# A change to a kernel

A Trainium2 kernel in Tile. Each change is traced through the code before it is run; then its result is given, and at the end why.

## The inputs

From the reference program:

~~~python
D_MODEL = 1024
BATCH = 1
SEQ = 128
DEPTH = 1
DEC_BATCH = 1
DEC_SEQ = 512
PAST_LEN = 128
GRID_W = 64
Q_BLOCK = 128
ROPE_BASE = 10000.0
NORM_EPS = 1e-6
MASK_VALUE = -1e30
LOG_FLOOR = 1e-30
N_MOD = 6
N_BRANCH = 4
BRANCH_W = 512
D_FF = 4 * D_MODEL
HGRN_HEADS = 4
HGRN_DK = 128
HGRN_DV = 128
HGRN_CHUNK = 32
SWA_HEADS = 8
SWA_KV_HEADS = 2
SWA_HEAD_DIM = 64
SWA_WINDOW = 128
MLA_HEADS = 8
MLA_Q_RANK = 256
MLA_KV_RANK = 128
MLA_NOPE = 64
MLA_ROPE = 32
MLA_V = 64
GQA_HEADS = 8
GQA_KV_HEADS = 2
GQA_HEAD_DIM = 64
D_IN = sum(w for _, w in IN_SPLITS)
kernel_name = 'hybrid_diffusion_prefix_trunk_step'
~~~

The reference program's inputs, by name, type and shape:

~~~text
x_prompt: float32 [1, 128, 1024]
x_sample: float32 [1, 512, 1024]
state_hgrn: float32 [1, 1, 2, 4, 128, 128]
cache_swa_k: float32 [1, 1, 128, 2, 64]
cache_swa_v: float32 [1, 1, 128, 2, 64]
cache_mla_ckv: float32 [1, 1, 128, 128]
cache_mla_kr: float32 [1, 1, 128, 32]
cache_gqa_k: float32 [1, 1, 128, 2, 64]
cache_gqa_v: float32 [1, 1, 128, 2, 64]
c: float32 [1, 1024]
c_ctx: float32 [1024]
w_ada: float32 [1, 1024, 6144]
b_ada: float32 [1, 6144]
norm_mix_pre: float32 [1, 1024]
norm_mix_post: float32 [1, 1024]
norm_mlp_pre: float32 [1, 1024]
norm_mlp_post: float32 [1, 1024]
w_in: float32 [1, 1024, 8608]
hgrn_lb_fwd: float32 [1, 512]
hgrn_lb_bwd: float32 [1, 512]
hgrn_norm: float32 [1, 512]
swa_sink: float32 [1, 8]
mla_q_norm: float32 [1, 256]
mla_kv_norm: float32 [1, 128]
mla_w_uq: float32 [1, 256, 768]
mla_w_ukv: float32 [1, 128, 1024]
gqa_q_norm: float32 [1, 64]
gqa_k_norm: float32 [1, 64]
w_branch: float32 [1, 4, 512, 1024]
w_out: float32 [1, 1024, 1024]
w_mlp_in: float32 [1, 1024, 4096]
w_mlp_out: float32 [1, 4096, 1024]
~~~

## The kernel

This version passes the check below. Parts that the changes do not touch are left out, as marked.

~~~python
from contextlib import ExitStack
import numpy as np
import concourse.bass as bass
import concourse.tile as tile
from concourse import mybir
from concourse._compat import with_exitstack
from concourse.masks import make_identity
F32 = mybir.dt.float32
F32R = mybir.dt.float32r
U8 = mybir.dt.uint8
AF = mybir.ActivationFunctionType
ALU = mybir.AluOpType
AX = mybir.AxisListType
PSUM = bass.MemoryType.PSUM
D = 1024
TS = 512
TP = 128
T = TS + TP
NT = T // 128
HALF = T // 2
DFF = 4096
EPS = 1e-6
LOG_FLOOR = 1e-30
NEG = -1e30
OFF = {}
# ... lines 26 to 29 left out
    OFF[_n] = _o
    _o += _w
LEVELS = (1, 2, 4, 8, 16, 32, 64)
SLOTS = 13
WBUFS = 3
def shape_constants():
    def rope(d):
        nf = d // 4
        inv = np.float32(10000.0) ** (-np.arange(nf, dtype=np.float32) / np.float32(nf))
        t = np.arange(TS)
        ang = np.stack([(t // 64).astype(np.float32)[:, None] * inv, (t % 64).astype(np.float32)[:, None] * inv], 1)
        cos = np.cos(ang)[:, :, None, :].repeat(2, 2)
        sin = np.sin(ang)
        sin = np.stack([sin, -sin], 2)
        both = np.stack([cos.reshape(TS, d), sin.reshape(TS, d)], 1).astype(np.float32)
        return both.reshape(4, 128, 2, d).transpose(1, 0, 2, 3)
# ... lines 46 to 56 left out
def trunk(ctx, tc, I, O):
    nc = tc.nc
    V, S, G, PE = nc.vector, nc.scalar, nc.gpsimd, nc.tensor
    dma = nc.sync.dma_start
    cp = ctx.enter_context(tc.tile_pool(name="cp", bufs=1))
    sm = ctx.enter_context(tc.tile_pool(name="sm", bufs=6))
    wp = ctx.enter_context(tc.tile_pool(name="wp", bufs=WBUFS))
    bg = ctx.enter_context(tc.tile_pool(name="bg", bufs=SLOTS))
    tk = ctx.enter_context(tc.tile_pool(name="tk", bufs=4))
    mixers = ExitStack()
    mc = mixers.enter_context(tc.tile_pool(name="mc", bufs=1))
    psm = ctx.enter_context(tc.tile_pool(name="psm", bufs=2, space=PSUM))
    pss = ctx.enter_context(tc.tile_pool(name="pss", bufs=2, space=PSUM))
    pst = ctx.enter_context(tc.tile_pool(name="pst", bufs=2, space=PSUM))
    def mm_tile():
        return psm.tile([128, 512], F32, tag="mm", name="mm")
    def sc_tile():
        return pss.tile([128, 2, 512], F32, tag="sc", name="sc")
    def sc_bank():
        return sc_tile()[:, 0]
    def tp_tile():
        return pst.tile([128, 4, 128], F32, tag="tp", name="tp")
    def pv_tile():
        return pst.tile([128, 512], F32, tag="tp", name="pv")
    def big(dt, *dims, name="g"):
        n = int(np.prod(dims))
        t = bg.tile([128, 2560], dt, tag="g", name=name)[:, 0:n]
        if len(dims) == 1:
            return t
        names = "abcd"[:len(dims)]
        return t.rearrange(f"p ({' '.join(names)}) -> p {' '.join(names)}", **dict(zip(names, dims)))
    def small(n=512, name="tk"):
        return tk.tile([128, 512], F32, tag="tk", name=name)[:, 0:n]
    def f(ap):
        return ap.bitcast(F32)
    def copy_r(eng, out, src):
        if eng is G:
            G.tensor_scalar(out=out, in0=src, scalar1=1.0, scalar2=1.0, op0=ALU.mult, op1=ALU.mult)
        elif eng is S:
            S.activation(out=out, in_=src, func=AF.Copy)
        else:
            V.tensor_copy(out=out, in_=src)
    def rest(out, src, hi):
        V.tensor_tensor(out=out, in0=src, in1=f(hi), op=ALU.subtract)
    ident = cp.tile([128, 128], F32, name="ident")
    make_identity(nc, ident)
    def x_rows(tt):
        return I['x_sample'][0, tt * 128:(tt + 1) * 128, :] if tt < 4 else I['x_prompt'][0]
# ... lines 105 to 113 left out
    rope_sb = mc.tile([128, 4 * 2 * 64 + 4 * 2 * 32], F32, name="rope_sb")
    lev_sb = mc.tile([128, 5, 128], U8, name="lev_sb")
    win_sb = mc.tile([128, 2, 128], F32, name="win_sb")
# ... lines 117 to 120 left out
    vcol = cp.tile([128, 44], F32, name="vcol")
    V.tensor_copy(out=vcol, in_=vt_ps[:, 0, 0:44])
    lb = cp.tile([128, 8], F32, name="lb")
    lbr = cp.tile([128, 8], F32, name="lbr")
    oml = cp.tile([128, 8], F32, name="oml")
    V.tensor_tensor(out=lbr, in0=vcol[:, 32:40], in1=vcol[:, 32:40], op=ALU.subtract)
    S.activation(out=lb, in_=lbr, func=AF.Exp)
    V.reciprocal(out=lbr, in_=lb)
    V.tensor_tensor(out=lb, in0=lb, in1=lbr, op=ALU.mult)
    V.tensor_tensor(out=lb, in0=lb, in1=lb, op=ALU.subtract)
    V.tensor_scalar(out=oml, in0=lb, scalar1=-1.0, scalar2=1.0, op0=ALU.mult, op1=ALU.add)
    csig = cp.tile([128, 16], F32, name="csig")
    S.activation(out=csig, in_=vcol[:, 0:16], func=AF.Sigmoid)
    cpad = cp.tile([128, 8, 32], F32, name="cpad")
    V.memset(cpad, 0.0)
    for g in range(2):
        V.tensor_tensor(out=cpad[:, :, g:g + 1], in0=csig[:, g * 8:g * 8 + 8].unsqueeze(2),
                        in1=vcol[:, g * 8:g * 8 + 8].unsqueeze(2), op=ALU.mult)
    ones12 = cp.tile([1, 32], F32, name="ones12")
    V.memset(ones12, 0.0)
    V.memset(ones12[:, 0:2], 1.0)
    pow_half = cp.tile([128, 8], F32, name="pow_half")
    V.memset(pow_half, -0.5)
    def rsqrt_mean(ssq, n, w, out):
        ms = sm.tile([128, 8], F32, tag="ms", name="ms")
        V.tensor_scalar(out=ms[:, 0:n], in0=ssq, scalar1=1.0 / w, scalar2=EPS, op0=ALU.mult, op1=ALU.add)
        G.tensor_tensor(out=out, in0=ms[:, 0:n], in1=pow_half[:, 0:n], op=ALU.pow)
    modcol = cp.tile([128, 6, 8, 2], F32, name="modcol")
    modrow = cp.tile([128, 256], F32, name="modrow")
    def ada(cols, wd, load, ps, put, row):
        def step(k):
            w = load(k)
            for j in range(4):
                PE.matmul(out=ps[32 * j:32 * j + 32, :], lhsT=cpad[:, k, :], rhs=w[:, wd * j:wd * j + wd],
                          start=(k == 0), stop=False, tile_position=(0, 32 * j))
# ... lines 156 to 175 left out
        def load(k):
            if k % 4 == 0:
                load.w = big(F32, 4, 512, name="wada")
                for part in range(2):
                    c0 = 1024 * part + 256 * q
                    dma(out=load.w[:, :, 256 * part:256 * part + 256],
                        in_=I['w_ada'][0, k * 128:k * 128 + 512, c0:c0 + 256].rearrange("(k p) c -> p k c", p=128))
            return load.w[:, k % 4]
        ps = tp_tile()[:, 0]
# ... lines 185 to 187 left out
    def ada_part(part, ps, row=None):
        c0 = 1024 * part
        def load(k):
            w = wp.tile([128, 1024], F32, tag="wr", name="wada")
            dma(out=w, in_=I['w_ada'][0, k * 128:k * 128 + 128, c0:c0 + 1024])
            return w
        put = [] if row is not None else [(part, 2 * j) for j in range(4)]
        return ada([c0 + 256 * j for j in range(4)], 256, load, ps, put, row)
    side = []
    def side_steps(n):
        for _ in range(min(n, len(side))):
            side.pop(0)()
    def mcol(which):
        return modcol[:, which]
    def make_scale(s, which, gain_rows, k0, n):
        gain = vcol[:, gain_rows + k0:gain_rows + k0 + n].unsqueeze(2).to_broadcast([128, n, 2])
        V.scalar_tensor_tensor(out=s[:, k0:k0 + n], in0=mcol(which)[:, k0:k0 + n], scalar=1.0, in1=gain, op0=ALU.add,
                               op1=ALU.mult)
    def new_T(n, name):
        his = [big(F32R, 4, T, name=name + "h") for _ in range(n // 4)]
        los = [big(F32R, 4, T, name=name + "l") for _ in range(n // 4)]
        return his, los, [(his[k // 4][:, k % 4], los[k // 4][:, k % 4]) for k in range(n)]
    def to_hT(xn, tt, scale, shift, his, los, k0, n):
        g = 0 if tt < 4 else 1
        tp = tp_tile()[:, 0:n]
# ... lines 213 to 219 left out
        hi, lo = (x[k0 // 4][:, k0 % 4:k0 % 4 + n, 128 * tt:128 * tt + 128] for x in (his, los))
        copy_r(G, hi, tmp)
        rest(lo, tmp, hi)
    def wtile(rows, k0, c0, n, nk):
        raw = wp.tile([128, 1024], F32, tag="wr", name="wr")
        hi = wp.tile([128, 1024], F32R, tag="wh", name="wh")
        lo = wp.tile([128, 1024], F32R, tag="wl", name="wl")
# ... lines 227 to 237 left out
    wtile.side = 0
    def plain(w):
        def rows(k0, nk, c0, n):
            yield slice(0, 128), w[k0 * 128:(k0 + nk) * 128, c0:c0 + n].rearrange("(k p) n -> p k n", p=128)
        return rows
    def wgroup(rows, c0, n, k0=0, nk=8):
        per = min(nk, 1024 // (128 if n <= 128 else 256 if n <= 256 else 512))
        out = []
        for k in range(0, nk, per):
            hi, lo = wtile(rows, k0 + k, c0, n, per)
            out += [(hi[:, j], lo[:, j]) for j in range(per)]
        return out
    def t_block(w, m0, X, evac, halves=((0, HALF), (HALF, HALF)), m=128, bank=mm_tile):
        nk = len(w)
        for t0, tn in halves:
            ps = bank()
            for k in range(nk):
                wh, wl = w[k][0][:, m0:m0 + m], w[k][1][:, m0:m0 + m]
                a, b = X[k][0][:, t0:t0 + tn], X[k][1][:, t0:t0 + tn]
                PE.matmul(out=ps[0:m, 0:tn], lhsT=wh, rhs=a, start=(k == 0), stop=False)
                PE.matmul(out=ps[0:m, 0:tn], lhsT=wh, rhs=b, start=False, stop=False)
                PE.matmul(out=ps[0:m, 0:tn], lhsT=wl, rhs=a, start=False, stop=(k == nk - 1))
            evac(ps[0:m, 0:tn], t0, tn)
    def tok_block(w, n, X, tt, ps=None, start=True, stop=True):
        nk = len(w)
        ps = mm_tile() if ps is None else ps
        for k in range(nk):
            a, b = X[k][0][:, 128 * tt:128 * tt + 128], X[k][1][:, 128 * tt:128 * tt + 128]
            PE.matmul(out=ps[:, 0:n], lhsT=a, rhs=w[k][0], start=(start and k == 0), stop=False)
            PE.matmul(out=ps[:, 0:n], lhsT=a, rhs=w[k][1], start=False, stop=False)
            PE.matmul(out=ps[:, 0:n], lhsT=b, rhs=w[k][0], start=False, stop=(stop and k == nk - 1))
        return ps
    def tok_group(rows, c0, n, X, parts=2, ready=lambda part: None):
        a, b, c = sc_tile(), sc_tile(), mm_tile()
        banks = [a[:, 0], a[:, 1], b[:, 0], b[:, 1], c]
        nk = 8 // parts
        for part in range(parts):
            ready(part)
            w = wgroup(rows, c0, n, k0=nk * part, nk=nk)
            for tt in range(NT):
                tok_block(w, n, X[nk * part:nk * part + nk], tt, ps=banks[tt], start=(part == 0), stop=(part == parts - 1))
        return banks
    w_in = plain(I['w_in'][0])
    h_hi, h_lo, hT = new_T(8, "hT")
    xn_all = [big(F32, 2, D, name="xn01"), big(F32, 2, D, name="xn23"), big(F32, 1, D, name="xn4")]
    for tt in range(NT):
        x = xn_all[tt // 2][:, tt % 2]
        dma(out=x, in_=x_rows(tt))
        ssq = sm.tile([128, 1], F32, tag="ssq", name="ssq")
        S.activation(out=sc_tile().rearrange("p a n -> p (a n)"), in_=x, func=AF.Square, accum_out=ssq)
        r = sm.tile([128, 1], F32, tag="rstd", name="rstd")
        rsqrt_mean(ssq, 1, D, r)
        V.tensor_scalar(out=x, in0=x, scalar1=r, scalar2=None, op0=ALU.mult)
    s1 = cp.tile([128, 8, 2], F32, name="s1")
    sh1 = mcol(0)
    hV = big(F32, NT, 512, name="hV")
    def early(q):
        ada_quarter(q)
        make_scale(s1, 1, 16, 2 * q, 2)
        for tt in range(NT):
            to_hT(xn_all[tt // 2][:, tt % 2], tt, s1, sh1, h_hi, h_lo, 2 * q, 2)
    hv_ps = tok_group(w_in, OFF['hi'], 512, hT, 4, early)
    for tt in range(NT):
        S.activation(out=hV[:, tt], in_=hv_ps[tt], func=AF.Copy)
# ... lines 302 to 304 left out
    V.tensor_copy(out=lev_sb, in_=lev_f)
    dma(out=win_sb, in_=I['k_win'])
    sink_b = cp.tile([128, 8], F32, name="sink_b")
    dma(out=sink_b, in_=I['swa_sink'][0].partition_broadcast(128))
    nsink = cp.tile([128, 8], F32, name="nsink")
    V.tensor_scalar(out=nsink, in0=sink_b, scalar1=-1.0, scalar2=None, op0=ALU.mult)
    OT = {}
    def new_o(n):
        OT[n] = new_T(4, "o")[2]
    def o_evac(n, c, t0, src):
        hi, lo = (x[:, t0:t0 + 128] for x in OT[n][c])
        S.activation(out=hi, in_=src, func=AF.Copy)
        rest(lo, src, hi)
    def hgrn_project(hp):
        qa = big(F32, 4, T, name="qA")
        q = qa[:, 0:2]
        w = wgroup(w_in, OFF['hq'] + 256 * hp, 256)
        for m in range(2):
            def ev(ps, t0, tn, m=m):
                S.activation(out=q[:, m, t0:t0 + tn], in_=ps, func=AF.Sigmoid)
                V.tensor_tensor(out=q[:, m, t0:t0 + tn], in0=q[:, m, t0:t0 + tn], in1=ps, op=ALU.mult)
            t_block(w, 128 * m, hT, ev)
        fg = big(F32, 2, 2, T, name="hf")
        kk = big(F32, 2, 2, T, name="hk")
        for d, nm in enumerate(('hff', 'hfb')):
            w = wgroup(w_in, OFF[nm] + 256 * hp, 256)
            for m in range(2):
                col = 4 * d + 2 * hp + m
                def ev(ps, t0, tn, m=m, d=d):
                    S.activation(out=fg[:, d, m, t0:t0 + tn], in_=ps, func=AF.Sigmoid)
                    S.activation(out=kk[:, d, m, t0:t0 + tn], in_=ps, func=AF.Sigmoid, scale=-1.0)
                t_block(w, 128 * m, hT, ev)
                V.tensor_scalar(out=fg[:, d, m], in0=fg[:, d, m], scalar1=oml[:, col:col + 1],
                                scalar2=lb[:, col:col + 1], op0=ALU.mult, op1=ALU.add)
                G.tensor_scalar(out=kk[:, d, m], in0=kk[:, d, m], scalar1=oml[:, col:col + 1], scalar2=1.0,
                                op0=ALU.mult, op1=ALU.mult)
            V.tensor_scalar(out=fg[:, d], in0=fg[:, d], scalar1=LOG_FLOOR, scalar2=None, op0=ALU.max)
        return qa, fg, kk
    def hgrn_levels(qa, fg, kk, hx):
        fl = lambda t: t.rearrange("p m t -> p (m t)")
        q = qa[:, 0:2]
        A = fl(qa[:, 2:4]).rearrange("p (i t) -> p i t", t=128)
        QPt = hx.tile([128, 2, 2, T], F32, tag="QP", name="QP")
        QP = [QPt[:, d] for d in range(2)]
        for d in range(2):
            V.tensor_tensor(out=QP[d], in0=q, in1=fg[:, d], op=ALU.mult)
        KR = [kk[:, d] for d in range(2)]
        KS = hx.tile([128, 2048], F32, tag="St", name="KS")[:, 0:2 * T].rearrange("p (m t) -> p m t", m=2)
        G.tensor_tensor(out=KS, in0=KR[0], in1=KR[1], op=ALU.add)
        P = [[fg[:, d, m] for m in range(2)] for d in range(2)]
        for m in range(2):
            sc = sc_tile()
            L = sc.rearrange("p a (b t) -> p (a b) t", t=128)
            for c in range(5):
                PE.matmul(out=L[:, c, :], lhsT=KS[:, m, 128 * c:128 * c + 128], rhs=q[:, m, 128 * c:128 * c + 128],
                          start=True, stop=True)
            V.tensor_tensor(out=A[:, 5 * m:5 * m + 5], in0=L[:, 0:5], in1=ident.unsqueeze(1).to_broadcast([128, 5, 128]),
                            op=ALU.mult)
        for li, h in enumerate(LEVELS):
            nn = T // (2 * h)
            for m in range(2):
                sc = sc_tile()
                L = sc.rearrange("p a (b t) -> p (a b) t", t=128)
                for c in range(5):
                    if h >= 32:
                        for s0 in range(0, 128, h):
                            d = (s0 // h) % 2
                            t0 = s0 + h - 2 * h * d
                            PE.matmul(out=L[s0:s0 + h, c, t0:t0 + h], lhsT=KR[d][:, m, 128 * c + s0:128 * c + s0 + h],
                                      rhs=QP[d][:, m, 128 * c + t0:128 * c + t0 + h], start=True, stop=True,
                                      tile_position=(0, s0))
                        continue
                    for d in range(2):
                        rhs = QP[d][:, m, 128 * c:128 * c + 128].rearrange("p (n a h) -> p n a h", a=2, h=h)[:, :, 1 - d]
                        out = L[:, c].rearrange("p (n a h) -> p n a h", a=2, h=h)[:, :, 1 - d]
                        PE.matmul(out=out, lhsT=KR[d][:, m, 128 * c:128 * c + 128], rhs=rhs, start=True, stop=True)
                for d in range(2):
                    pv = P[d][m].rearrange("p (n a h) -> p n a h", a=2, h=h)[:, :, :, (h - 1) * d]
                    qv = QP[d][:, m].rearrange("p (n a h) -> p n a h", a=2, h=h)
                    kv = KR[d][:, m].rearrange("p (n a h) -> p n a h", a=2, h=h)
                    s, o = 1 - d, d
                    bc = lambda x: x.unsqueeze(2).to_broadcast([128, nn, h])
                    V.tensor_tensor(out=qv[:, :, s], in0=qv[:, :, s], in1=bc(pv[:, :, o]), op=ALU.mult)
                    G.tensor_tensor(out=kv[:, :, o], in0=kv[:, :, o], in1=bc(pv[:, :, s]), op=ALU.mult)
                    V.tensor_tensor(out=pv[:, :, d], in0=pv[:, :, 0], in1=pv[:, :, 1], op=ALU.mult)
                if h < 32:
                    V.copy_predicated(out=A[:, 5 * m:5 * m + 5], mask=lev_sb[:, li:li + 1].to_broadcast([128, 5, 128]),
                                      data=L[:, 0:5])
                    continue
                for s0 in range(0, 128, h):
                    t0 = s0 + h - 2 * h * ((s0 // h) % 2)
                    V.tensor_copy(out=A[s0:s0 + h, 5 * m:5 * m + 5, t0:t0 + h], in_=L[s0:s0 + h, 0:5, t0:t0 + h])
        return qa, A, QP, KR, P
    def hgrn_out(hp, qa, A, QP, KR, P, hV, hG, hx):
        need = {0: [0, 1, 2, 4], 1: [3, 2, 1, 4]}
        st = hx.tile([128, 4, 4, 128], F32, tag="St", name="St")
# ... lines 401 to 428 left out
        on = qa[:, 0:2].rearrange("p m t -> p (m t)").rearrange("p (i v) -> p i v", v=128)
        for cs in ((4,), (0, 1, 2, 3)):
            n = 2 * len(cs)
            po = sc_tile().rearrange("p a (i v) -> p (a i) v", v=128)[:, 0:n]
            ssq = sm.tile([128, 8], F32, tag="ssq8", name="ssq8")[:, 0:n]
# ... lines 434 to 443 left out
            r = sm.tile([128, 8], F32, tag="rs8", name="rs8")[:, 0:n]
            rsqrt_mean(ssq, n, 128, r)
            for m in range(2):
# ... lines 447 to 455 left out
                hi, lo = (x[:, t] for x in OT[0][hd])
                S.activation(out=hi, in_=src, func=AF.Copy, scale=gain)
                V.scalar_tensor_tensor(out=lo, in0=src, scalar=gain, in1=f(hi), op0=ALU.mult, op1=ALU.subtract)
    def gates(n):
        sig = [big(F32, 4, T, name="sig") for _ in range(2)]
        for kk in range(8):
            g = sig[kk // 4]
            def ev(ps, t0, tn):
                S.activation(out=g[:, kk % 4, t0:t0 + tn], in_=ps, func=AF.Copy)
            t_block(wgroup(w_in, OFF['gates'] + n * 1024 + kk * 128, 128), 0, hT, ev)
            if kk % 4 == 3:
                S.activation(out=g, in_=g, func=AF.Sigmoid)
        return sig
    with tc.tile_pool(name="hx", bufs=1) as hx:
        qfk = hgrn_project(0)
        hG = big(F32, NT, 512, name="hG")
        for c2 in range(2):
            w = wgroup(w_in, OFF['hg'] + 256 * c2, 256)
            for tt in range(NT):
                ps = tok_block(w, 256, hT, tt)
                g = hG[:, tt, 256 * c2:256 * c2 + 256]
                S.activation(out=g, in_=ps[:, 0:256], func=AF.Sigmoid)
                V.tensor_tensor(out=g, in0=g, in1=ps[:, 0:256], op=ALU.mult)
        OT[0] = []
        lev = hgrn_levels(*qfk, hx)
        qfk = hgrn_project(1)
        hgrn_out(0, *lev, hV, hG, hx)
        sig0 = gates(0)
        with tc.high_priority():
            lev = hgrn_levels(*qfk, hx)
            hgrn_out(1, *lev, hV, hG, hx)
    at = mixers.enter_context(tc.tile_pool(name="at", bufs=2))
    def rope(x, n, d, tt, table, out, perm=False):
        cos = table[:, tt, 0].unsqueeze(1).to_broadcast([128, n, d])
        sin = table[:, tt, 1].unsqueeze(1).to_broadcast([128, n, d])
        t2 = small(n * d, name="rt")
        xv = x.rearrange("p (n d) -> p n d", d=d)
        G.tensor_tensor(out=t2.rearrange("p (n d) -> p n d", d=d), in0=xv, in1=sin, op=ALU.mult)
        V.tensor_tensor(out=out.rearrange("p (n d) -> p n d", d=d), in0=xv, in1=cos, op=ALU.mult)
        nf = d // 4
        ov = out.rearrange("p (a h f) -> p a h f", h=2, f=nf)
        tv = t2.rearrange("p (a h f) -> p a h f", h=2, f=nf)
        for h in range(2):
            V.tensor_tensor(out=ov[:, :, h], in0=ov[:, :, h], in1=tv[:, :, 1 - h], op=ALU.add)
    def q_evac(src, Q, hs, t0, tn, scale):
        for a in range(2):
            q_split(src, Q[a][:, hs, t0:t0 + tn], a, scale)
    def q_split(src, Qa, a, scale):
        r, o = slice(64 * a, 64 * a + 64), slice(64 - 64 * a, 128 - 64 * a)
        S.activation(out=Qa[r], in_=src[r], func=AF.Copy, scale=scale)
        V.scalar_tensor_tensor(out=Qa[o], in0=src[r], scalar=scale, in1=f(Qa[r]), op0=ALU.mult, op1=ALU.subtract)
    def k_evac(src, K, k0, kn):
        for a in range(2):
            r, o = slice(64 * a, 64 * a + 64), slice(64 - 64 * a, 128 - 64 * a)
            hi = K[r, a, k0:k0 + kn]
            S.activation(out=hi, in_=src[r], func=AF.Copy)
            copy_r(G, K[o, a, k0:k0 + kn], f(hi))
            rest(K[r, 2, k0:k0 + kn], src[r], hi)
    def unit(n, c, heads, qt, nk, score, pv_mm, sink=False, bands=None):
        negm = sm.tile([128, 2], F32, tag="negm", name="negm")
        den = sm.tile([128, 2], F32, tag="den", name="den")
        rden = sm.tile([128, 2], F32, tag="rden", name="rden")
        Pt = at.tile([128, 2, 640], F32, tag="P", name="P")
        W = nk * 128
        def weigh(i):
            G.tensor_scalar(out=Pt[:, i, 0:W], in0=Pt[:, i, 0:W], scalar1=rden[:, i:i + 1], scalar2=1.0,
                            op0=ALU.mult, op1=ALU.mult)
# ... lines 523 to 532 left out
        else:
# ... lines 534 to 551 left out
            if sink:
                es = sm.tile([128, 2], F32, tag="es", name="es")
# ... lines 554 to 559 left out
        PT = at.tile([128, 5, 2, 128], F32, tag="PT", name="PT")
        for j, kt in enumerate(range(0, nk, 2)):
# ... lines 562 to 566 left out
            if j % 2 == 0:
                S.activation(out=PT[:, kt:kt + kn], in_=tp[:, 0:kn], func=AF.Copy)
            else:
                V.tensor_copy(out=PT[:, kt:kt + kn], in_=tp[:, 0:kn])
        o = pv_tile()
        for kt in range(nk):
            for a in range(2):
                pv_mm(o[64 * a:64 * a + 64, 0:128], a, kt, PT[:, kt, a], kt == 0, kt == nk - 1)
        o_evac(n, c, 128 * qt, o[:, 0:128])
    def gqa_like(n, qn, kn, ck, cv, ok, ov_, norm):
        new_o(n)
        Q = [big(F32R, 4, T, name=f"Q{a}") for a in range(2)]
        K = big(F32R, 3, T + 128, name="K")
        Vt = mc.tile([128, 6, 128], F32, tag="Vt", name="Vt")
        ctxk = small(128, name="ctxk")
        dma(out=ctxk, in_=ck.rearrange("t k d -> t (k d)"))
        dma(out=Vt[:, 0], in_=cv.rearrange("t k d -> t (k d)"))
        def keys_T(src, k0):
            tp = tp_tile()
            PE.transpose(out=tp[:, 0], in_=src, identity=ident)
            k_evac(tp[:, 0], K, k0, 128)
        keys_T(ctxk, 0)
        wk = wgroup(w_in, OFF[kn], 256)
        for tt in range(NT):
            ps = tok_block(wk, 256, hT, tt, sc_bank())
            key0 = 128 * (tt + 1)
            S.activation(out=Vt[:, tt + 1], in_=ps[:, 128:256], func=AF.Copy)
            if tt == 4:
                dma(out=ov_, in_=Vt[:, 5])
            keys_T(prepare(tt, ps, 2, norm and norm[1], ok), key0)
        def q_cols(c0, j2):
            def rows(k0, nk, _, n):
                src = I['w_in'][0, k0 * 128:(k0 + nk) * 128, c0:c0 + 512].rearrange(
                    "(k p) (a j d) -> p k j a d", p=128, a=2, j=4)
                for k in range(nk):
                    for j in range(2):
                        yield (slice(0, 128), k, slice(128 * j, 128 * j + 128)), src[:, k, 2 * j2 + j]
            return rows
        for j2 in range(2):
            wq = wgroup(q_cols(OFF[qn], j2), 0, 256)
            for tt in range(NT):
                ps = tok_block(wq, 256, hT, tt, sc_bank())
                x = prepare(tt, ps, 4, norm and norm[0], None)
                tp = tp_tile()
                for j in range(2):
                    PE.transpose(out=tp[:, j], in_=x[:, 128 * j:128 * j + 128], identity=ident)
                q_evac(tp[:, 0:2], Q, slice(2 * j2, 2 * j2 + 2), 128 * tt, 128, 0.125)
        return Q, K, Vt
    def prepare(tt, ps, nh, gain, dram):
        w = nh * 64
        x = small(w, name="tx")
        if gain is not None:
            xv = x.rearrange("p (n d) -> p n d", d=64)
            S.activation(out=x, in_=ps[:, 0:w], func=AF.Square)
            ssq = sm.tile([128, 8], F32, tag="ssq8", name="ssq8")[:, 0:nh]
            V.tensor_reduce(out=ssq, in_=xv, axis=AX.X, op=ALU.add)
            r = sm.tile([128, 8], F32, tag="rs8", name="rs8")[:, 0:nh]
            rsqrt_mean(ssq, nh, 64, r)
            V.tensor_tensor(out=xv, in0=ps[:, 0:w].rearrange("p (n d) -> p n d", d=64),
                            in1=r.unsqueeze(2).to_broadcast([128, nh, 64]), op=ALU.mult)
            V.tensor_tensor(out=xv, in0=xv, in1=gain.unsqueeze(1).to_broadcast([128, nh, 64]), op=ALU.mult)
        else:
            S.activation(out=x, in_=ps[:, 0:w], func=AF.Copy)
        if tt < 4:
            xr = small(w, name="txr")
            rope(x, nh, 64, tt, rope64, xr)
            return xr
        if dram is not None:
            dma(out=dram, in_=x)
        return x
    def qk_mm(out, Qa, Ka, Klo, a):
        r = slice(64 * a, 64 * a + 64)
        PE.matmul(out=out, lhsT=Qa, rhs=Ka, start=True, stop=False)
        PE.matmul(out=out, lhsT=Qa[r], rhs=Klo[r], start=False, stop=True)
    yT = [big(F32, 4, T, name="yT") for _ in range(2)]
    def branch_rows(n, paired):
        w = I['w_branch'][0, n]
        def rows(k0, nk, c0, nn):
            if not paired:
                yield slice(0, 128), w[k0 * 128:(k0 + nk) * 128, c0:c0 + nn].rearrange("(k p) n -> p k n", p=128)
            else:
                for kv in range(2):
                    r0 = kv * 256 + k0 * 64
                    yield slice(64 * kv, 64 * kv + 64), w[r0:r0 + nk * 64, c0:c0 + nn].rearrange("(k p) n -> p k n", p=64)
        return rows
    def merge(n, paired, sig, out=None):
        rows = branch_rows(n, paired)
        for c2 in range(4):
            wb = wgroup(rows, c2 * 256, 256, nk=4)
            for m in range(2):
                kk = 2 * c2 + m
                g, y = sig[kk // 4][:, kk % 4], yT[kk // 4][:, kk % 4]
                def ev(ps, t0, tn, kk=kk, g=g, y=y):
                    t = slice(t0, t0 + tn)
                    if n == 0:
                        V.tensor_tensor(out=y[:, t], in0=ps, in1=g[:, t], op=ALU.mult)
                    else:
                        V.tensor_tensor(out=g[:, t], in0=ps, in1=g[:, t], op=ALU.mult)
                        V.tensor_tensor(out=y[:, t], in0=y[:, t], in1=g[:, t], op=ALU.add)
                    if out is not None:
                        hi, lo = out[kk]
                        S.activation(out=hi[:, t], in_=y[:, t], func=AF.Copy)
                        rest(lo[:, t], y[:, t], hi[:, t])
                t_block(wb, 128 * m, OT[n], ev)
    ada_ps = sc_tile()
    side += ada_part(2, ada_ps[:, 0, 0:256], modrow)
    side += ada_part(3, ada_ps[:, 0, 256:512])
    side += ada_part(4, ada_ps[:, 1, 0:256])
    wtile.side = 4
    wtile.side = 3
    merge(0, False, sig0)
    side_steps(len(side))
    wtile.side = 0
    def run_gqa(n, Q, K, Vt, tiles, sink, bands):
        for qt in range(5):
            ks = tiles(qt)
            for j in range(4):
                def score(out, a, k0, kn):
                    Qa = Q[a][:, j, 128 * qt:128 * qt + 128]
                    done = 0
                    while done < kn:
                        first = ks[(k0 + done) // 128] * 128 + (k0 + done) % 128
                        step = 128 - (k0 + done) % 128
                        while done + step < kn and ks[(k0 + done + step) // 128] * 128 == first + step:
                            step += 128
                        step = min(step, kn - done)
                        qk_mm(out[:, done:done + step], Qa, K[:, a, first:first + step], K[:, 2, first:first + step], a)
                        done += step
                def pv_mm(out, a, kt, PTa, start, stop):
                    PE.matmul(out=out, lhsT=Vt[:, ks[kt], 64 * a:64 * a + 64], rhs=PTa, start=start, stop=stop)
                unit(n, j, (j, 4 + j), qt, len(ks), score, pv_mm, sink=sink, bands=bands(qt))
    Q, K, Vt = gqa_like(1, 'sq', 'sk', I['cache_swa_k'][0, 0], I['cache_swa_v'][0, 0], O['swa_k'], O['swa_v'], None)
    swa_tiles = lambda qt: [5] if qt == 4 else [0] + [b + 1 for b in range(max(0, qt - 1), min(4, qt + 2))]
    swa_bands = lambda qt: {0: (256, 1, False), 1: (128, 0, True), 2: (128, 0, True), 3: (128, 0, False), 4: None}[qt]
    run_gqa(1, Q, K, Vt, swa_tiles, True, swa_bands)
    sig1 = gates(1)
    qg_b = cp.tile([128, 64], F32, name="qg_b")
    kg_b = cp.tile([128, 64], F32, name="kg_b")
    dma(out=qg_b, in_=I['gqa_q_norm'][0].partition_broadcast(128))
    dma(out=kg_b, in_=I['gqa_k_norm'][0].partition_broadcast(128))
    Q, K, Vt = gqa_like(3, 'gq', 'gk', I['cache_gqa_k'][0, 0], I['cache_gqa_v'][0, 0], O['gqa_k'], O['gqa_v'],
                        (qg_b, kg_b))
    full_tiles = lambda qt: [5] if qt == 4 else [0, 1, 2, 3, 4]
    run_gqa(3, Q, K, Vt, full_tiles, False, lambda qt: None)
    merge(1, True, sig1)
    sig3 = gates(3)
    def mla():
        n = 2
        MS = 96.0 ** -0.5
# ... lines 716 to 718 left out
        dma(out=kg, in_=I['mla_kv_norm'][0].partition_broadcast(128))
        cq = big(F32R, 2, 2, T, name="cq")
        cX = [(cq[:, 0, k], cq[:, 1, k]) for k in range(2)]
        kv3 = big(F32R, 3, T + 128, name="ckv")
        kX = [(kv3[:, 0], kv3[:, 1])]
        KRo = kv3[0:96, 2]
        def ckv_T(src, k0):
            tp = tp_tile()
            PE.transpose(out=tp[:, 0], in_=src, identity=ident)
            hi = kv3[:, 0, k0:k0 + 128]
            S.activation(out=hi, in_=tp[:, 0], func=AF.Copy)
            rest(kv3[:, 1, k0:k0 + 128], tp[:, 0], hi)
        def kr_T(src, k0):
            t = small(96, name="kr3")
            G.tensor_copy(out=t.rearrange("p (a b) -> p a b", a=3), in_=src.unsqueeze(1).to_broadcast([128, 3, 32]))
            tp = tp_tile()
            PE.transpose(out=tp[0:96, 0], in_=t, identity=ident)
            S.activation(out=KRo[0:96, k0:k0 + 128], in_=tp[0:96, 0], func=AF.Copy)
            rest(KRo[64:96, k0:k0 + 128], tp[64:96, 0], KRo[64:96, k0:k0 + 128])
# ... lines 738 to 743 left out
        for tt in range(NT):
            ps = banks[tt]
            x = small(name="mtx")
            ssq = sm.tile([128, 2], F32, tag="ssq2", name="ssq2")
            S.activation(out=x[:, 0:256], in_=ps[:, 0:256], func=AF.Square, accum_out=ssq[:, 0:1])
            S.activation(out=x[:, 256:384], in_=ps[:, 256:384], func=AF.Square, accum_out=ssq[:, 1:2])
            r = sm.tile([128, 2], F32, tag="rs2", name="rs2")
# ... lines 751 to 768 left out
            hi = cq[:, 0, :, 128 * tt:128 * tt + 128]
            S.activation(out=hi, in_=tp[:, 0:2], func=AF.Copy)
            rest(cq[:, 1, :, 128 * tt:128 * tt + 128], tp[:, 0:2], hi)
        merge(3, True, sig3)
        sig = gates(n)
        wu = {}
        for nm, src, nk, a, b in (('uq', I['mla_w_uq'][0], 2, 64, 32), ('ukv', I['mla_w_ukv'][0], 1, 64, 64)):
            parts = ([], [])
            for k in range(nk):
                raw = wp.tile([128, 1024], F32, tag="wr", name="wr")
                wd = 8 * (a + b)
                dma(out=raw[:, 0:wd], in_=src[k * 128:(k + 1) * 128])
                hi = wp.tile([128, 1024], F32R, tag="wh", name="wh")
                lo = wp.tile([128, 1024], F32R, tag="wl", name="wl")
                rv = raw[:, 0:wd].rearrange("p (h e) -> p h e", h=8)
                for c0, cn, o0 in ((0, a, 0), (a, b, 8 * a)):
                    hv = hi[:, o0:o0 + 8 * cn].rearrange("p (h e) -> p h e", h=8)
                    lv = lo[:, o0:o0 + 8 * cn].rearrange("p (h e) -> p h e", h=8)
                    copy_r(G, hv, rv[:, :, c0:c0 + cn])
                    rest(lv, rv[:, :, c0:c0 + cn], hv)
                parts[0].append((hi[:, 0:8 * a], lo[:, 0:8 * a]))
                parts[1].append((hi[:, 8 * a:8 * (a + b)], lo[:, 8 * a:8 * (a + b)]))
            wu[nm] = parts
        new_o(n)
        qv = big(F32, 2560, name="qv")
        qrs = qv[:, 0:1024].rearrange("p (t c) -> p t c", t=4)
        qrp = small(256, name="qrp")
        qr = [qrs[:, tt] for tt in range(4)] + [qrp]
        for tt in range(NT):
            ps = tok_block(wu['uq'][1], 256, cX, tt, sc_bank())
            if tt < 4:
                x = small(256, name="qtx")
                S.activation(out=x, in_=ps[:, 0:256], func=AF.Copy)
                rope(x, 8, 32, tt, rope32, qr[tt])
            else:
                S.activation(out=qr[tt], in_=ps[:, 0:256], func=AF.Copy)
        mVt = mc.tile([128, 6, 128], F32, tag="Vt", name="mVt")
        Vs = [qv[:, 1024 + 768 * i:1792 + 768 * i].rearrange("p (t c) -> p t c", t=6) for i in range(2)] + [mVt]
        Vs += [Vs[0]]
        for jj in range(4):
            QQ = big(F32R, 4, T, name="mQ")
            Qa, QR = [QQ[:, a] for a in range(2)], [QQ[0:96, 2 + a] for a in range(2)]
            def ev(ps, t0, tn):
                for a in range(2):
                    q_split(ps, Qa[a][:, t0:t0 + tn], a, MS)
            t_block(wu['uq'][0], 128 * jj, cX, ev, bank=sc_bank)
            for t4, tts in ((0, range(4)), (4, range(4, 5))):
                tp = tp_tile()
                n4 = len(tts)
                for i, tt in enumerate(tts):
                    PE.transpose(out=tp[0:64, i], in_=qr[tt][:, 64 * jj:64 * jj + 64], identity=ident)
# ... lines 820 to 833 left out
            K = big(F32R, 3, T + 128, name="mK")
            def ev(ps, t0, tn):
                k_evac(ps, K, t0, tn)
            t_block(wu['ukv'][0], 128 * jj, kX, ev, halves=((0, 384), (384, 384)), bank=sc_bank)
            for qt in range(5):
                ks = full_tiles(qt)
                def score(out, a, k0, kn):
                    t = slice(128 * qt, 128 * qt + 128)
                    b = slice(ks[0] * 128 + k0, ks[0] * 128 + k0 + kn)
                    r = slice(64 * a, 64 * a + 64)
                    PE.matmul(out=out, lhsT=Qa[a][:, t], rhs=K[:, a, b], start=True, stop=False)
                    PE.matmul(out=out, lhsT=Qa[a][r, t], rhs=K[r, 2, b], start=False, stop=False)
                    PE.matmul(out=out, lhsT=QR[a][:, t], rhs=KRo[:, b], start=False, stop=True)
                def pv_mm(out, a, kt, PTa, start, stop):
                    PE.matmul(out=out, lhsT=Vt[:, ks[kt], 64 * a:64 * a + 64], rhs=PTa, start=start, stop=stop)
                unit(n, jj, (0, 1), qt, len(ks), score, pv_mm)
        return sig
    def gate_rows(row, post):
        gpost = big(F32, D, name="gpost")
        dma(out=gpost, in_=post.partition_broadcast(128))
        t = big(F32, 2, D, name="G")
        for g in range(2):
            for jj in range(2):
                ps = mm_tile()
                for j in range(2):
                    r = 32 * (2 * jj + j) + g
                    PE.matmul(out=ps[:, 256 * j:256 * j + 256], lhsT=ident[:, r:r + 1].to_broadcast([128, 128]),
                              rhs=row, start=True, stop=True)
                c = slice(512 * jj, 512 * jj + 512)
                V.tensor_tensor(out=t[:, g, c], in0=ps, in1=gpost[:, c], op=ALU.mult)
        return t
    sig = mla()
    G1 = gate_rows(modrow, I['norm_mix_post'][0])
    s2 = cp.tile([128, 8, 2], F32, name="s2")
# ... lines 868 to 872 left out
    mx = ctx.enter_context(tc.tile_pool(name="mx", bufs=2))
    def rows_of(tag):
        t = [big(F32, 2, D, name=tag) for _ in range(2)] + [mx.tile([128, 1, D], F32, tag=tag, name=tag, bufs=1)]
        return lambda tt: t[tt // 2][:, tt % 2]
    x1 = rows_of("x1")
    wo = plain(I['w_out'][0])
    h_hi, h_lo, hT = new_T(8, "h2T")
    def finish_half(src, y, tt, j, Grow, ssq):
        c = slice(512 * j, 512 * j + 512)
        junk = mx.tile([128, 512], F32, tag="junk", name="junk", bufs=1)
        S.activation(out=junk, in_=src, func=AF.Square, accum_out=ssq[:, j:j + 1])
        V.tensor_tensor(out=y[:, c], in0=src, in1=Grow[:, 0 if tt < 4 else 1, c], op=ALU.mult)
    def finish(y, ssq, x):
        r = sm.tile([128, 1], F32, tag="rstd", name="rstd")
        V.tensor_tensor(out=r, in0=ssq[:, 0:1], in1=ssq[:, 1:2], op=ALU.add)
        rsqrt_mean(r, 1, D, r)
        for j in range(2):
            c = slice(512 * j, 512 * j + 512)
            V.scalar_tensor_tensor(out=y[:, c], in0=y[:, c], scalar=r, in1=x[:, c], op0=ALU.mult, op1=ALU.add)
    ssqs = cp.tile([128, 2, NT, 2], F32, name="ssqs")
    banks = tok_group(wo, 0, 512, yX)
    w_hi, w_lo = big(F32R, 4, 512, name="woh"), big(F32R, 4, 512, name="wol")
    for k in (0, 2):
        raw = wp.tile([128, 1024], F32, tag="wr", name="wr").rearrange("p (k n) -> p k n", k=2)
# ... lines 897 to 899 left out
    for tt in range(NT):
        finish_half(banks[tt], x1(tt), tt, 0, G1, ssqs[:, 0, tt])
    w = [(w_hi[:, k], w_lo[:, k]) for k in range(4)] + wgroup(wo, 512, 512, k0=4, nk=4)
    for tt in range(NT):
        ps = tok_block(w, 512, yX, tt)
        finish_half(ps, x1(tt), tt, 1, G1, ssqs[:, 0, tt])
        x = mx.tile([128, D], F32, tag="x", name="x", bufs=3)
        dma(out=x, in_=x_rows(tt))
        finish(x1(tt), ssqs[:, 0, tt], x)
        ssq = sm.tile([128, 1], F32, tag="ssq", name="ssq")
        S.activation(out=x, in_=x1(tt), func=AF.Square, accum_out=ssq)
        r = sm.tile([128, 1], F32, tag="rstd", name="rstd")
        rsqrt_mean(ssq, 1, D, r)
        V.tensor_scalar(out=x, in0=x1(tt), scalar1=r, scalar2=None, op0=ALU.mult)
        for k0 in (0, 4):
            to_hT(x, tt, s2, sh2, h_hi, h_lo, k0, 4)
    w1, w2 = plain(I['w_mlp_in'][0]), plain(I['w_mlp_out'][0])
    y2 = rows_of("y2")
    side += ada_part(5, sc_tile()[:, 0, 0:256], modrow)
    wtile.side = 1
    NQ = 8
    for qd in range(NQ):
        if qd == NQ // 2:
            side_steps(len(side))
            G2 = gate_rows(modrow, I['norm_mlp_post'][0])
        hhi, hlo, hid = new_T(4, "hid")
        for m in range(4):
            hi, lo = hid[m]
            def ev(ps, t0, tn, hi=hi, lo=lo):
                sq = mx.tile([128, HALF], F32, tag="relu2", name="relu2", bufs=3)
                S.activation(out=sq, in_=ps, func=AF.Relu)
                V.tensor_tensor(out=sq, in0=sq, in1=sq, op=ALU.mult)
                S.activation(out=hi[:, t0:t0 + tn], in_=sq, func=AF.Copy)
                rest(lo[:, t0:t0 + tn], sq, hi[:, t0:t0 + tn])
            t_block(wgroup(w1, qd * 512 + 128 * m, 128), 0, hT, ev)
        for j in range(2):
            w = wgroup(w2, 512 * j, 512, k0=4 * qd, nk=4)
            for tt in range(NT):
                ps = tok_block(w, 512, hid, tt)
                ys = y2(tt)[:, 512 * j:512 * j + 512]
                if qd == 0:
                    S.activation(out=ys, in_=ps, func=AF.Copy)
                else:
                    V.tensor_tensor(out=ys, in0=ps, in1=ys, op=ALU.add)
                if qd == NQ - 1:
                    finish_half(ys, y2(tt), tt, j, G2, ssqs[:, 1, tt])
                    if j == 1:
# ... lines 947 to 951 left out
_OUTS = (('y_prompt', (1, 128, 1024)), ('y_sample', (1, 512, 1024)), ('state', (1, 1, 2, 4, 128, 128)),
         ('swa_k', (128, 128)), ('swa_v', (128, 128)), ('mla_ckv', (128, 128)), ('mla_kr', (128, 32)),
         ('gqa_k', (128, 128)), ('gqa_v', (128, 128)))
_FULL = {'swa_k': (1, 1, 128, 2, 64), 'swa_v': (1, 1, 128, 2, 64), 'mla_ckv': (1, 1, 128, 128),
         'mla_kr': (1, 1, 128, 32), 'gqa_k': (1, 1, 128, 2, 64), 'gqa_v': (1, 1, 128, 2, 64)}
def kernel(**inputs):
# ... lines 958 to 960 left out
    arrays, I = {}, {}
    tables, levels, win = shape_constants()
    for name, a in list(inputs.items()) + [('k_rope', tables), ('k_lev', levels), ('k_win', win)]:
        a = np.ascontiguousarray(a)
        arrays[f"in_{name}"] = a
        I[name] = nc.dram_tensor(f"in_{name}", a.shape, mybir.dt.from_np(a.dtype), kind="ExternalInput").ap()
    O = {name: nc.dram_tensor(f"out_{name}", shape, F32, kind="ExternalOutput").ap() for name, shape in _OUTS}
# ... lines 968 to 972 left out
~~~

## The check

Each version is built for the chip and then run in the instruction-level simulator with its race detector on. The run must end, and the outputs must be finite and agree with the reference within bounds. A version can fail by a data race, a semaphore race, a deadlock, NaN or inf, wrong values, a read of memory that it has not written, or a refusal by the build. The simulator fills memory that was never written with NaN and refuses most reads of bytes that still belong to an earlier tile. Tile gives a tile its slot at its first write; tiles of one tag take their slots in the order in which the code first writes them, while other ready work may be reordered; a deadlock over slots is found when the kernel is built.

## Change 1, to the kernel above

~~~diff
--- before.py
+++ after.py
@@ -480,9 +480,9 @@
         lev = hgrn_levels(*qfk, hx)
         qfk = hgrn_project(1)
         hgrn_out(0, *lev, hV, hG, hx)
+        lev = hgrn_levels(*qfk, hx)
         sig0 = gates(0)
         with tc.high_priority():
-            lev = hgrn_levels(*qfk, hx)
             hgrn_out(1, *lev, hV, hG, hx)
     at = mixers.enter_context(tc.tile_pool(name="at", bufs=2))
     def rope(x, n, d, tt, table, out, perm=False):
@@ -575,7 +575,6 @@
         o_evac(n, c, 128 * qt, o[:, 0:128])
     def gqa_like(n, qn, kn, ck, cv, ok, ov_, norm):
         new_o(n)
-        Q = [big(F32R, 4, T, name=f"Q{a}") for a in range(2)]
         K = big(F32R, 3, T + 128, name="K")
         Vt = mc.tile([128, 6, 128], F32, tag="Vt", name="Vt")
         ctxk = small(128, name="ctxk")
@@ -602,16 +601,19 @@
                     for j in range(2):
                         yield (slice(0, 128), k, slice(128 * j, 128 * j + 128)), src[:, k, 2 * j2 + j]
             return rows
-        for j2 in range(2):
+        def queries(j2):
+            QQ = big(F32R, 2, 2, T, name="Q")
+            Q = [QQ[:, a] for a in range(2)]
             wq = wgroup(q_cols(OFF[qn], j2), 0, 256)
             for tt in range(NT):
-                ps = tok_block(wq, 256, hT, tt, sc_bank())
+                ps = tok_block(wq, 256, hT, tt)
                 x = prepare(tt, ps, 4, norm and norm[0], None)
                 tp = tp_tile()
                 for j in range(2):
                     PE.transpose(out=tp[:, j], in_=x[:, 128 * j:128 * j + 128], identity=ident)
-                q_evac(tp[:, 0:2], Q, slice(2 * j2, 2 * j2 + 2), 128 * tt, 128, 0.125)
-        return Q, K, Vt
+                q_evac(tp[:, 0:2], Q, slice(0, 2), 128 * tt, 128, 0.125)
+            return Q
+        return queries, K, Vt
     def prepare(tt, ps, nh, gain, dram):
         w = nh * 64
         x = small(w, name="tx")
@@ -677,12 +679,13 @@
     merge(0, False, sig0)
     side_steps(len(side))
     wtile.side = 0
-    def run_gqa(n, Q, K, Vt, tiles, sink, bands):
-        for qt in range(5):
-            ks = tiles(qt)
-            for j in range(4):
+    def run_gqa(n, queries, K, Vt, tiles, sink, bands):
+        for j2 in range(2):
+            Q = queries(j2)
+            for qt, i in [(qt, i) for qt in range(5) for i in range(2)]:
+                ks, j = tiles(qt), 2 * j2 + i
                 def score(out, a, k0, kn):
-                    Qa = Q[a][:, j, 128 * qt:128 * qt + 128]
+                    Qa = Q[a][:, i, 128 * qt:128 * qt + 128]
                     done = 0
                     while done < kn:
                         first = ks[(k0 + done) // 128] * 128 + (k0 + done) % 128
@@ -695,19 +698,19 @@
                 def pv_mm(out, a, kt, PTa, start, stop):
                     PE.matmul(out=out, lhsT=Vt[:, ks[kt], 64 * a:64 * a + 64], rhs=PTa, start=start, stop=stop)
                 unit(n, j, (j, 4 + j), qt, len(ks), score, pv_mm, sink=sink, bands=bands(qt))
-    Q, K, Vt = gqa_like(1, 'sq', 'sk', I['cache_swa_k'][0, 0], I['cache_swa_v'][0, 0], O['swa_k'], O['swa_v'], None)
+    queries, K, Vt = gqa_like(1, 'sq', 'sk', I['cache_swa_k'][0, 0], I['cache_swa_v'][0, 0], O['swa_k'], O['swa_v'], None)
     swa_tiles = lambda qt: [5] if qt == 4 else [0] + [b + 1 for b in range(max(0, qt - 1), min(4, qt + 2))]
     swa_bands = lambda qt: {0: (256, 1, False), 1: (128, 0, True), 2: (128, 0, True), 3: (128, 0, False), 4: None}[qt]
-    run_gqa(1, Q, K, Vt, swa_tiles, True, swa_bands)
+    run_gqa(1, queries, K, Vt, swa_tiles, True, swa_bands)
     sig1 = gates(1)
     qg_b = cp.tile([128, 64], F32, name="qg_b")
     kg_b = cp.tile([128, 64], F32, name="kg_b")
     dma(out=qg_b, in_=I['gqa_q_norm'][0].partition_broadcast(128))
     dma(out=kg_b, in_=I['gqa_k_norm'][0].partition_broadcast(128))
-    Q, K, Vt = gqa_like(3, 'gq', 'gk', I['cache_gqa_k'][0, 0], I['cache_gqa_v'][0, 0], O['gqa_k'], O['gqa_v'],
+    queries, K, Vt = gqa_like(3, 'gq', 'gk', I['cache_gqa_k'][0, 0], I['cache_gqa_v'][0, 0], O['gqa_k'], O['gqa_v'],
                         (qg_b, kg_b))
     full_tiles = lambda qt: [5] if qt == 4 else [0, 1, 2, 3, 4]
-    run_gqa(3, Q, K, Vt, full_tiles, False, lambda qt: None)
+    run_gqa(3, queries, K, Vt, full_tiles, False, lambda qt: None)
     merge(1, True, sig1)
     sig3 = gates(3)
     def mla():
~~~

### Trace

1. The hunks in order.
- Hunk 1: `lev = hgrn_levels(*qfk, hx)` for pair 1 moves ahead of `gates(0)` and out of `high_priority`. It touches pool `hx` (bufs=1, tags "QP" and "St"), tag "g" (13 slots) and tag "sc".
- Hunk 2: the two `Q{a}` tiles of tag "g" are dropped from `gqa_like`.
- Hunk 3: the query loop becomes the closure `queries(j2)`, with one "g" tile `QQ` of shape (2, 2, 640). Its PSUM comes from tag "mm" instead of "sc", and `q_evac` uses `slice(0, 2)`.
- Hunk 4: `run_gqa` loops j2, then qt, then i. It reads `Q[a][:, i]` and sets `j = 2 * j2 + i`.
- Hunk 5: the call sites are renamed.

2. Hunk 1, `hx` slots. The order on tag "St" was KS(0), st(0), KS(1), st(1), and it stays that way, since `gates` uses no `hx` tile.
- KS(1) waits for the readers of st(0) in `hgrn_out(0)`, and QP(1) waits for the readers of QP(0) there. Both sets of readers come earlier in the code.
- Do any of them depend on `gates(0)`? `gates` reads only `w_in`, `hT` and its own `sig`, which is next read in `merge(0, False, sig0)`. Those waits carry no cycle.

3. Hunk 1, "g" slots at `gates(0)`.
- Live tiles: hT (2 hi + 2 lo = 4), hV and hG (2, read again in `hgrn_out(1)`), qa, fg, kk of pair 1 (3), and sig (2). That makes 11.
- The OT[0] tiles are made in lines left out of `hgrn_out`. With at most 4 tiles as `new_T` would shape them, and 2 by the `new_T(4, ...)` pattern, the likely count is 13.
- `hgrn_levels` calls no `big`. It returns `KR` (views of kk), `P` (views of fg) and `qa`, and all three go to `hgrn_out(1)`. So those tiles were live across `gates(0)` before the change and are live across it after.
- The set of live "g" tiles at each first write is therefore the same in both versions. The move cannot raise the peak.

4. Hunk 1, PSUM. `hgrn_levels` takes only `sc_tile()`. `gates` takes "mm" through `t_block`, plus `wp` tiles.
- The first-write order within each tag is unchanged, because the two functions share no tag.
- Each `sc` tile is read by V (`tensor_tensor`, `copy_predicated` or `tensor_copy`) after its matmuls and then frees its slot. Dropping `high_priority` alters the schedule and leaves the data dependencies as they were.

5. Hunk 3, the shape of `QQ`. 2·2·640 = 2560, which equals the tile width `[128, 2560]` in `big`. The view is "p a b c", so `QQ[:, a]` is [128, 2, 640], and the dtype is F32R as before.
- `q_evac` writes `Q[a][:, 0:2, 128tt:128tt+128]`. For tt=0 these are columns 0–127, for tt=2 columns 256–383, and for tt=4 columns 512–639.
- `q_split` writes rows `r` through `S.activation` and rows `o` through `V.scalar_tensor_tensor`. For a=0 that is 0–63 then 64–127, and for a=1 the reverse.
- The source `tp[:, 0:2]` is [128, 2, 128], which matches the destination. Over a, i and tt, all 2560 columns on 128 partitions are written before `queries` returns.

6. Hunk 4, index mapping. Before, transpose j of half j2 landed at head slot 2·j2 + j and was read as `Q[a][:, j]` with unit index j.
- Now it lands at slot i = j of the tile for j2, and the unit uses `j = 2 * j2 + i`.
- j2=0, qt=0, i=0 gives j=0, heads (0, 4), columns 0–127.
- j2=0, qt=2, i=1 gives j=1, columns 256–383.
- j2=1, qt=4, i=1 gives j=3, heads (3, 7), ks=[5], columns 512–639.
- `q_cols` loads `src[:, k, 2 * j2 + j]`, the same weight columns for the same head.
- `o_evac(n, c, 128 * qt, ...)` with c=j covers all 4×5 blocks of OT[n] once each. The mapping agrees.

7. Closures. `score` and `pv_mm` bind `Q`, `i`, `qt` and `ks` late. In the printed lines `unit` calls `pv_mm` within its own body. The calls to `score` sit in lines left out of `unit`, and the printed lines defer nothing past the return.
- `queries` binds `hT`, which is rebound by `new_T(8, "h2T")` only after both `run_gqa` calls. It also binds `prepare`, which is defined before the first call.

8. PSUM tag "mm" in `queries`. `tok_block` with `ps=None` takes `mm_tile()`, [128, 512] fp32, one bank. It writes `ps[:, 0:256]` with `start=(start and k == 0)`.
- `prepare` reads `ps[:, 0:256]` on S and, with a gain, on V. Both engines may read PSUM.
- The S read feeds `ssq` and `r`, which the V read needs, so the two reads of the bank are ordered by data.
- Is an "mm" tile held across this loop? `merge(0)` has read all of its tiles, and `ada_ps` is "sc" and is drained by `side_steps(len(side))`. The printed parts of `unit` use "tp" tiles.
- Trip tt=2 waits for `prepare` of tt=0 to free a slot, and that needs nothing later.

9. "g" count during branch 1.
- Live: hT 4, yT 2 (written in `merge(0)`), OT[1] 2, K 1, QQ(0) 1, QQ(1) 1. That is 11, the same as with the old Q0 and Q1.
- Then `gates(1)` adds sig1 (2).

10. "g" count during branch 3.
- Live: hT 4, yT 2, OT[1] 2 and sig1 2 (both held until `merge(1)`), which is 10.
- First writes go K (11), QQ(0) (12), then OT[3] hi (13) at the first `o_evac`. OT[3] lo would be the 14th, against 13 slots.
- This disagrees with the passing code, so the count is redone against `new_T`: `n // 4` = 1 hi and 1 lo for n=4, so OT is 2 tiles, and `yT` is `range(2)`, 2 tiles. For hT, `new_T(8)` gives 2 + 2 = 4. sig is 2.
- The base is 4+2+2+2 = 10. The old code then needed K, Q0, Q1 and OT[3] hi and lo, which is 15, yet it passes with 13.

11. Correction to step 10. `merge(1, True, sig1)` reads sig1 and OT[1], both complete after `gates(1)`, and other ready work may be reordered, so it could free 4 slots.
- Its tiles on "wr", "wh", "wl" and "mm" follow those of branch 3 in code order. In the old code all of branch 3's weights (wk, both wq) come before any unit. `merge(1)` could therefore run after them, with K, Q0 and Q1 filling slots 11–13, then free sig1 and OT[1] so that OT[3] could be written. That explains the pass.
- In the new code `wq` for j2=1 also precedes `merge(1)` on the `wp` tags, and the "mm" tiles of `queries(1)` precede those of `merge(1)`.

12. The new order on tag "g" is K, QQ(0), OT[3] hi, OT[3] lo, QQ(1).
- OT[3] lo needs a 14th slot. QQ(0) and K are freed only after later units, which stall on "tp" slots behind `rest(lo, src, hi)`. hT and yT are long-lived. So only `merge(1)` can free a slot.
- `merge(1)` needs "mm" tiles after the five of `queries(1)`. Those tiles are freed by `prepare` into "tk" tiles (4 slots, `tx` and `txr`), and `txr` is freed by transposes into "tp".
- The `tp` tiles of `queries(1)` come after every "tp" tile of the j2=0 units in first-write order, and the first unit's `o` is held by the blocked `rest`.
- So `txr` is never freed. "tk" fills after about three trips, the fifth "mm" tile of `queries(1)` is never read out, and `merge(1)` cannot proceed far. Freeing one sig tile takes 8 "mm" tiles. The cycle closes.

13. Weighing. Indices, shapes and hunk 1 close cleanly. The slot cycle of step 12 holds on every schedule: OT[3] lo waits on `merge(1)`, which waits on `queries(1)`, which waits on the j2=0 units. The forecast is a deadlock found at build.

Verdict before the run: it deadlocks (chance of passing: 8 in 100).

### Result

The version deadlocked.

~~~text
DeadlockException: Deadlock detected!
Tile ol_5575 (needed by I-6159, InstTensorTensor from kernel.py::100) is waiting for a slot of tag 'g' of pool 'bg' (bufs=13); all of that tag's slots are held by K_5576, Q_5847, hTh_124, hTh_125, hTl_126, hTl_127, oh_3587, oh_5574, ol_3588, sig_5102, sig_5103, yT_3149, yT_3150.
Tile tp_6235 (needed by I-6236, InstMatmult from kernel.py::566) is waiting for a slot of tag 'tp' (without tag= or offset=, a tile's tag is its name) of pool 'pst' (bufs=2); all of that tag's slots are held by pv_6147, pv_6199.
Tile sc_6372 (needed by I-6373, InstMatmult from kernel.py::641) is waiting for a slot of tag 'sc' (without tag= or offset=, a tile's tag is its name) of pool 'pss' (bufs=2); all of that tag's slots are held by sc_6320, sc_6329.
Tile P_6319 (needed by I-6326, InstActivation from kernel.py::529) is waiting for a slot of tag 'P' (without tag= or offset=, a tile's tag is its name) of pool 'at' (bufs=2); all of that tag's slots are held by P_6215, P_6267.
Tile txr_6732 (needed by I-6735, InstTensorTensor from kernel.py::494) is waiting for a slot of tag 'tk' of pool 'tk' (bufs=4); all of that tag's slots are held by rt_6733, tx_6722, txr_6636, txr_6684.
Tile mm_7308 (needed by I-7309, InstMatmult from kernel.py::257) is waiting for a slot of tag 'mm' (without tag= or offset=, a tile's tag is its name) of pool 'psm' (bufs=2); all of that tag's slots are held by mm_6745, mm_6793.
Tile wh_7503 (needed by I-7507, InstTensorScalarPtr from kernel.py::94) is waiting for a slot of tag 'wh' (without tag= or offset=, a tile's tag is its name) of pool 'wp' (bufs=3); all of that tag's slots are held by wh_7302, wh_7369, wh_7436.
Tile wr_7687 (needed by I-7690, InstDMACopy from kernel.py::232) is waiting for a slot of tag 'wr' (without tag= or offset=, a tile's tag is its name) of pool 'wp' (bufs=3); all of that tag's slots are held by wr_7502, wr_7571, wr_7629.
[cut]
~~~

## Trying a fix

Step 12 found this: `ol_5575`, OT[3] lo, needs a fourteenth "g" slot while `oh_3587`, `ol_3588`, `sig_5102` and `sig_5103` wait for `merge(1)`. `mm_7308` waits behind `mm_6745` and `mm_6793`, `txr_6732` behind full "tk", and `tp_6235` behind `pv_6147` and `pv_6199`.

~~~diff
--- before.py
+++ after.py
@@ -711,6 +711,6 @@
                         (qg_b, kg_b))
     full_tiles = lambda qt: [5] if qt == 4 else [0, 1, 2, 3, 4]
+    merge(1, True, sig1)
     run_gqa(3, queries, K, Vt, full_tiles, False, lambda qt: None)
-    merge(1, True, sig1)
     sig3 = gates(3)
     def mla():
~~~

`merge(1)` now takes its "mm" and weight tiles ahead of both query halves and needs nothing from branch 3's units. At that point "g" holds 11 tiles: hT 4, yT 2, OT[1] 2, sig1 2 and K. The merge frees 4, and QQ(0), OT[3] hi and lo and QQ(1) bring the count back to 11. The order of additions into yT stays 0, 1, 3. A race in the moved `hgrn_levels`, hidden by the refusal, is the remaining risk, and a small one. Chance of passing: 90 in 100.

The patched version passed the check.

The run confirms that the patch cures the fault: with `merge(1)` ahead of both query halves the build finds no slot cycle, and the hidden race that the forecast feared did not show; the patched version was not run on a chip. It gives up the late place of the merge: the tiles of both query halves now follow those of `merge(1)` on the tags that they share. Another place is the bank of `queries`: returning it to `sc_bank()` would likely leave "mm" to the merge, but that was not run.

## Why change 1 failed

A tile takes its slot at its first write, and tiles of one tag are first written in code order. So the work that frees a slot must not wait, through any tag, on work that itself waits for the tile needing that slot.

The late `merge(1, True, sig1)` also stands in the original kernel. There both query halves preceded every unit and used `sc_bank()`, so the merge could run first. Change 1 put `queries(1)`, now on tag "mm", behind the j2=0 units and ahead of the merge, so the merge waits on the units that wait for its slots.

On a chip. The build stops while the instructions are being ordered, so no program exists and nothing reaches a chip.

The trace in hindsight. Steps 10 to 12 decided it: the count of holders matches the message tile for tile, and step 11 explained why the original survived.

The message sharpens step 12. Tag "tk" also holds `rt`, so it fills in trip tt=2. Both "mm" slots are held, and `mm_7308`, numbered just after `wh_7302`, is the first bank that `merge(1)` asks for in `t_block`. The merge gets no bank at all, which goes beyond "cannot proceed far". The `wh` holders are numbered among the tiles of `merge(1)`, so the `wq` order raised in step 11 is likely no link in the cycle.

Step 3 guessed the OT[0] count from left-out lines of `hgrn_out`, and step 7 rested on left-out lines of `unit`. The trace named no second fault, and the patched version showed none.

To carry over. When a change moves a producer loop between consumers or onto another pool tag, count the live tiles of each tag at every first write. If the count exceeds `bufs`, check that the later code which frees a slot does not queue on any tag behind the stalled work.
